# A change to a kernel

A Trainium2 kernel in Tile. Each change is traced through the code before it is run; then its result is given, and at the end why.

## The inputs

From the reference program:

~~~python
D_MODEL = 1024
BATCH = 1
SEQ = 1024
DEPTH = 1
DEC_BATCH = 8
DEC_SEQ = 8
PAST_LEN = 4096
PAGE_SIZE = 128
ATT_HEADS = 16
ATT_KV_HEADS = 4
ATT_GROUP = ATT_HEADS // ATT_KV_HEADS
HEAD_DIM = 64
ATT_WIDTH = ATT_HEADS * HEAD_DIM
KV_WIDTH = ATT_KV_HEADS * HEAD_DIM
WINDOW = 128
CACHE_WIN = min(WINDOW, PAST_LEN)
ROT_DIM = HEAD_DIM // 4
ROPE_THETA = 500000.0
SSM_HEADS = 16
SSM_HEAD_DIM = 64
SSM_WIDTH = SSM_HEADS * SSM_HEAD_DIM
SSM_GROUPS = 2
SSM_HPG = SSM_HEADS // SSM_GROUPS
SSM_GROUP_W = SSM_WIDTH // SSM_GROUPS
D_STATE = 128
CONV_W = 4
SSM_CHUNK = 128
CONV_DIM = SSM_WIDTH + 2 * SSM_GROUPS * D_STATE
MIX_WIDTH = ATT_WIDTH + SSM_WIDTH
IN_PROJ = ATT_WIDTH + 2 * KV_WIDTH + SSM_WIDTH + CONV_DIM + SSM_HEADS
SPLIT_IDX = [ATT_WIDTH, ATT_WIDTH + KV_WIDTH, ATT_WIDTH + 2 * KV_WIDTH,
             ATT_WIDTH + 2 * KV_WIDTH + SSM_WIDTH,
             ATT_WIDTH + 2 * KV_WIDTH + SSM_WIDTH + CONV_DIM]
FF_RAW = -(-8 * D_MODEL // 3)
EPS = 1e-6
def setup_inputs(seed: int = 0) -> dict:
    key = jax.random.key(seed)
    ks = jax.random.split(key, 24)
    def nrm(k, shape, scale):
        return jax.random.normal(k, shape, F32) * scale
    dt0 = jnp.exp(jax.random.uniform(ks[10], (DEPTH, SSM_HEADS), F32, math.log(1e-3), math.log(1e-1)))
    return {
        "x_prompt": nrm(ks[0], (BATCH, SEQ, D_MODEL), 1.0),
        "x_sample": nrm(ks[1], (DEC_BATCH, DEC_SEQ, D_MODEL), 1.0),
        "cache_k_win": nrm(ks[2], (DEPTH, DEC_BATCH, CACHE_WIN, ATT_KV_HEADS, HEAD_DIM), 1.0),
        "cache_v_win": nrm(ks[3], (DEPTH, DEC_BATCH, CACHE_WIN, ATT_KV_HEADS, HEAD_DIM), 1.0),
        "state_conv": nrm(ks[4], (DEPTH, DEC_BATCH, CONV_W - 1, CONV_DIM), 1.0),
        "state_ssm": nrm(ks[5], (DEPTH, DEC_BATCH, SSM_HEADS, SSM_HEAD_DIM, D_STATE), 0.1),
        "g_pre_mix": 1.0 + nrm(ks[6], (DEPTH, D_MODEL), 0.02),
        "w_in": nrm(ks[7], (DEPTH, D_MODEL, IN_PROJ), D_MODEL ** -0.5),
        "attn_sinks": nrm(ks[8], (DEPTH, ATT_HEADS), 1.0),
        "conv_w": nrm(ks[9], (DEPTH, CONV_W, CONV_DIM), CONV_W ** -0.5),
        "conv_b": nrm(ks[11], (DEPTH, CONV_DIM), 0.02),
        "dt_bias": dt0 + jnp.log(-jnp.expm1(-dt0)),
        "a_log": jnp.log(jax.random.uniform(ks[12], (DEPTH, SSM_HEADS), F32, 1.0, 16.0)),
        "d_skip": 1.0 + nrm(ks[13], (DEPTH, SSM_HEADS), 0.02),
        "g_ssm_out": 1.0 + nrm(ks[14], (DEPTH, SSM_WIDTH), 0.02),
        "w_out": nrm(ks[15], (DEPTH, MIX_WIDTH, D_MODEL), MIX_WIDTH ** -0.5),
        "g_post_mix": 1.0 + nrm(ks[16], (DEPTH, D_MODEL), 0.02),
        "g_pre_ffn": 1.0 + nrm(ks[17], (DEPTH, D_MODEL), 0.02),
        "w_gate": nrm(ks[18], (DEPTH, D_MODEL, D_FF), D_MODEL ** -0.5),
        "w_up": nrm(ks[19], (DEPTH, D_MODEL, D_FF), D_MODEL ** -0.5),
        "w_down": nrm(ks[20], (DEPTH, D_FF, D_MODEL), D_FF ** -0.5),
        "g_post_ffn": 1.0 + nrm(ks[21], (DEPTH, D_MODEL), 0.02),
    }
def setup_inputs(seed=0):
    import zlib
    import numpy as np
    out = dict(_drawn_inputs(seed))
    spreads = {}
    factors = {'attn_sinks': 23.313,
     'd_skip': 18.017,
     'g_ssm_out': 3.543,
     'g_post_mix': 3.479,
     'g_pre_ffn': 3.425,
     'g_post_ffn': 16.319}
    for name, (base, spread) in spreads.items():
        noise = np.random.default_rng([zlib.crc32(name.encode()), seed]).standard_normal(out[name].shape)
        drawn = base * np.exp(spread * noise) if base else spread * noise
        out[name] = __import__('jax').numpy.asarray(drawn.astype(out[name].dtype))
    for name, factor in factors.items():
        out[name] = (out[name] * factor).astype(out[name].dtype)
    return out
~~~

## The kernel

This version passes the check below. Parts that the changes do not touch are left out, as marked.

~~~python
import math
from contextlib import ExitStack
import numpy as np
import concourse.bass as bass
import concourse.tile as tile
from concourse import mybir
F32 = mybir.dt.float32
F32R = mybir.dt.float32r
AF = mybir.ActivationFunctionType
ALU = mybir.AluOpType
PSUM = bass.MemoryType.PSUM
DRAM = bass.MemoryType.DRAM
P = 128
DM = 1024
SEQ = 1024
NB = 8
NT = 8
NS = NB * NT
TOK = SEQ + NS
HD = 64
NFF = 22
EPS = 1e-6
CH = [(0, 384), (384, 384), (768, 320)]
FFG = [2, 3, 3, 3, 3, 3, 3, 2]
C_ID, C_MASK, C_CB, C_CBS, C_BLK, C_W = 0, 128, 512, 640, 704, 712
V_GPRE, V_CW, V_CB, V_DSK, V_GSSM, V_GPM, V_GPF, V_GPO, V_SINK, V_SINKS, V_W = (
    0, 8, 56, 68, 76, 84, 92, 100, 108, 124, 125)
def hybrid_layer(ctx, tc, A):
    nc = tc.nc
    v, s, g, t = nc.vector, nc.scalar, nc.gpsimd, nc.tensor
    dma = nc.sync.dma_start
    def pool(name, bufs=1, space=None):
# ... lines 33 to 38 stand in the diff
    sp = ctx.enter_context(pool("small"))
    dr = ctx.enter_context(pool("dram", space=DRAM))
    pp = ctx.enter_context(pool("psum", space=PSUM))
    def ps(tag, name):
        return pp.tile([P, 512], F32, tag=tag, name=name, bufs={"mm": 3, "s": 2, "t": 2, "o": 1}[tag])
    cst = cp.tile([P, C_W], F32, name="cst")
    vec = cp.tile([P, V_W], F32, name="vec")
    ones = cp.tile([P, P], F32, name="ones")
    g.memset(ones, 1.0)
    ident = cst[:, C_ID:C_ID + P]
    def xtile(c, name, dt=F32R):
        return xp.tile([P, 8, CH[c][1]], dt, tag="x", bufs=6, name=name)
    def stage(n, name):
        return sp.tile([P, n], F32, tag="st", bufs=4, name=name)
    def fr(x):
        return x.bitcast(F32)
    def on(e, f):
        (s.copy if e is s else e.tensor_copy)(*f)
    def load_w(src, K, M, name, wq=None):
        with tc.high_priority():
            raw = wp.tile([P, K, M], F32, tag="raw", bufs=4, name=name + "r")
            dma(raw, src)
            hi = (wq or wp).tile([P, K, M], F32R, tag="hi", bufs=3 if wq else 5, name=name + "h")
            lo = (wq or wp).tile([P, K, M], F32R, tag="lo", bufs=3 if wq else 5, name=name + "l")
            s.copy(hi, raw)
            g.tensor_sub(lo, raw, fr(hi))
        return hi, lo
    def load_w8(src, M, name, wq=None):
        out = []
# ... lines 68 to 81 stand in the diff
        r0 = sp.tile([P, n], F32, tag="rs_r", bufs=1, name=name + "r")
        s.activation(r0, mv, AF.Ln)
        s.activation(r0, r0, AF.Exp, scale=-0.5)
        v.tensor_mul(mv, mv, r0)
        v.scalar_tensor_tensor(mv, mv, -0.5, r0, ALU.mult, ALU.mult)
        R = sp.tile([P, n], F32, tag="rs_R", bufs=2, name=name + "R")
        v.scalar_tensor_tensor(R, mv, 1.5, r0, ALU.add, ALU.mult)
        return R
    q_scr = [dr.tile([P, 4, TOK], F32, name="q_scr%d" % p) for p in range(2)]
    k_scr = [dr.tile([P, TOK], F32, name="k_scr%d" % p) for p in range(2)]
    v_scr = [dr.tile([P, TOK], F32, name="v_scr%d" % p) for p in range(2)]
    z_scr = dr.tile([P, 8, TOK], F32, name="z_scr")
    x_scr = dr.tile([P, 8, TOK], F32, name="x_scr")
    y_scr = dr.tile([P, 8, TOK], F32, name="y_scr")
    x2_scr = dr.tile([P, 8, TOK], F32, name="x2_scr")
    ac_scr = dr.tile([16, TOK], F32, name="ac_scr")
    xh, xl = [], []
    with pool("norm") as tp:
        for c, (c0, n) in enumerate(CH):
# ... lines 101 to 109 left out
            ss = ps("o", "ss%d" % c)
# ... lines 111 to 116 left out
            R = rsqrt(ss[:, :n], n, 1.0 / DM, "rs%d" % c)
            h_, l_ = xtile(c, "xh%d" % c), xtile(c, "xl%d" % c)
            for k in range(8):
                e = v if k % 2 else g
                e.tensor_mul(xin[:, k, :], xin[:, k, :], R)
                gk = vec[:, V_GPRE + k:V_GPRE + k + 1]
                s.mul(h_[:, k, :], xin[:, k, :], gk)
                v.scalar_tensor_tensor(l_[:, k, :], xin[:, k, :], gk, fr(h_[:, k, :]), ALU.mult, ALU.subtract)
            xh.append(h_)
            xl.append(l_)
    def xs_of(c):
        return [(xh[c][:, k, :], xl[c][:, k, :]) for k in range(8)]
    def in_proj(i, evac, M=P):
# ... lines 130 to 136 stand in the diff
    bcp = mixp.enter_context(pool("bc"))
    BC = [bcp.tile([P, TOK], F32, name="bc%d" % i) for i in range(4)]
    ADT = bcp.tile([P, 9, 80], F32, name="ADT")
    with pool("dtp") as vp:
        u = vp.tile([16, TOK], F32, name="dt_u")
        e_ = vp.tile([16, TOK], F32, name="dt_e")
        w_ = vp.tile([16, TOK], F32, name="dt_w")
        AD = vp.tile([80, TOK], F32, name="AD")
        dtc = vp.tile([16, 2], F32, name="dtc")
        smk = vp.tile([16, TOK], F32, name="smk16")
# ... lines 147 to 153 stand in the diff
        v.tensor_scalar(w_, e_, 1.0, None, ALU.add)
        v.scalar_tensor_tensor(e_, w_, -1.0, e_, ALU.add, ALU.subtract)
        s.activation(w_, w_, AF.Ln)
        v.tensor_sub(w_, w_, e_)
        v.scalar_tensor_tensor(u, u, 0.0, w_, ALU.max, ALU.add)
        v.tensor_copy(AD[32:48], u)
        v.tensor_scalar(w_, u, dtc[:, 1:2], -1.0, ALU.mult, ALU.mult)
        v.tensor_tensor_scan(AD[0:16], smk, w_, 0.0, ALU.mult, ALU.add)
        dma(ac_scr, AD[0:16])
# ... lines 163 to 168 left out
        for c in range(9):
            nt = P if c < 8 else NS
            tp_ = ps("t", "adT")
            t.transpose(tp_[:nt, :80], AD[:, c * P:c * P + nt], cst[:80, C_ID:C_ID + 80])
            s.copy(ADT[:nt, c, :], tp_[:nt, :80])
    with pool("conv") as cvp:
# ... lines 175 to 179 left out
        def conv_tile(wi, ti, dst):
            buf = cvp.tile([P, SB + 88], F32, tag="cbuf", bufs=2, name="cbuf")
            g.memset(buf[:, 0:3], 0.0)
            sb = buf[:, SB:].rearrange("p (b t) -> p b t", b=NB)
            g.tensor_copy(sb[:, :, 0:3], cvs[:, ti])
            def ev(c, c0, n, o):
                m = min(n, SEQ - c0)
# ... lines 187 to 193 stand in the diff
            cw = V_CW + 4 * ti
            v.tensor_scalar(acc[:, :L], buf[:, 0:L], vec[:, cw:cw + 1], vec[:, V_CB + ti:V_CB + ti + 1], ALU.mult, ALU.add)
            for k in range(1, 4):
                v.scalar_tensor_tensor(acc[:, :L], buf[:, k:k + L], vec[:, cw + k:cw + k + 1], acc[:, :L], ALU.mult, ALU.add)
            s.activation(dst[:, :SEQ], acc[:, :SEQ], AF.Silu)
            s.activation(dst[:, SEQ:].rearrange("p (b t) -> p b t", b=NB),
                         acc[:, SB:].rearrange("p (b t) -> p b t", b=NB)[:, :, 0:8], AF.Silu)
        for i in range(4):
            conv_tile(12 + i, 8 + i, BC[i])
        for i in range(8):
            xo = cvp.tile([P, TOK], F32, tag="xo", bufs=2, name="xo")
            conv_tile(16 + i, i, xo)
            dma(x_scr[:, i, :], xo)
        dma(A["o_conv"], ncv)
    with pool("ssd") as sd, pool("rope") as rp:
# ... lines 209 to 302 stand in the diff
        dma(cosT, A["cos"])
        dma(sinT, A["sin"])
        def rope_evac(dst):
            def f(c, c0, n, o):
                a = rp.tile([P, n], F32, tag="ra", bufs=3, name="ra")
                s.copy(a, o)
                b = rp.tile([P, n], F32, tag="rb", bufs=3, name="rb")
                v.stream_shuffle(b, a, shuf)
                g.tensor_mul(b, b, sinT[:, c0:c0 + n])
                v.tensor_mul(a, a, cosT[:, c0:c0 + n])
                v.tensor_add(a, a, b)
                dma(dst[:, c0:c0 + n], a)
            return f
        def spill_evac(dst):
            def f(c, c0, n, o):
                a = stage(n, "stg")
# ... lines 319 to 330 stand in the diff
    def softmax(ap, mx, name, nh, nsk, sk, tile_w):
        nm = ap.tile([P, nh], F32, tag="nm", bufs=2, name=name + "nm")
        v.scalar_tensor_tensor(nm, mx, -0.125, nsk, ALU.mult, ALU.min)
        es = ap.tile([P, nh], F32, tag="es", bufs=2, name=name + "es")
        v.tensor_add(es, nm, sk)
        s.activation(es, es, AF.Exp)
        den = ap.tile([P, nh], F32, tag="den", bufs=2, name=name + "den")
        for h in range(nh):
            w = tile_w(h)
            s.activation(w, w, AF.Exp, bias=nm[:, h:h + 1], scale=0.125, accum_out=den[:, h:h + 1])
        v.tensor_add(den, den, es)
        v.reciprocal(den, den)
# ... lines 343 to 352 stand in the diff
        kd = ap.tile([P, 2, P], F32, tag="kd", bufs=2, name=nm + "k")
        for hh in range(2):
            dma(kd[HD * hh:HD * hh + HD], k_scr[p][:, b0:b0 + P].rearrange("(e f) t -> f e t", e=2))
        vb = ap.tile([P, P], F32, tag="vb", bufs=2, name=nm + "vb")
        dma(vb, v_scr[p][:, b0:b0 + P])
        vps = ps("t", nm + "vt")
# ... lines 359 to 418 stand in the diff
            dma(kvn[:, p, 0, :], k_scr[p][:, SEQ:])
            dma(kvn[:, p, 1, :], v_scr[p][:, SEQ:])
        nkv = ap.tile([NS, 2, 2 * P], F32, name="nkv")
        s0 = SEQ - CH[2][0]
        OS = [of[2][:, 4 * p:4 * p + 4, s0:].rearrange("p g (b t) -> p g b t", b=NB) for p in range(2)]
        for p in range(2):
            qs = ap.tile([P, 4, NS], F32, tag="qs", bufs=2, name="qs%d" % p)
            dma(qs, q_scr[p][:, :, SEQ:])
            g.memset(Qb[p], 0.0)
            for e in range(2):
                r = slice(HD * e, HD * e + HD)
                for gi in range(4):
                    o = (2 * p + e) * 32 + gi * 8
                    g.tensor_copy(Qb[p][r, :, o:o + 8], qs[r, gi, :].rearrange("p (b t) -> p b t", b=NB))
            for i in range(2):
                tp_ = ps("t", "nkvT")
                t.transpose(tp_[:NS, :P], kvn[:, p, i, :], ident)
                s.copy(nkv[:, i, p * P:p * P + P], tp_[:NS, :P])
        for i, o in enumerate((A["o_ks"], A["o_vs"])):
# ... lines 438 to 477 stand in the diff
        yt, zt = xtile(c, "yt%d" % c, F32), xtile(c, "zt%d" % c, F32)
        for gi in range(2):
            nm = "g%d_%d" % (c, gi)
            ks = slice(4 * gi, 4 * gi + 4)
            yg, zg = yt[:, ks, :], zt[:, ks, :]
            dma(yg, y_scr[:, ks, c0:c0 + n])
            dma(zg, z_scr[:, ks, c0:c0 + n])
            s.activation(zg, zg, AF.Silu)
            g.tensor_mul(yg, yg, zg)
# ... lines 487 to 492 stand in the diff
            for j in range(4):
                k = 4 * gi + j
                gk = vec[:, V_GSSM + k:V_GSSM + k + 1]
                v.tensor_mul(yt[:, k, :], yt[:, k, :], R)
                s.mul(h_[:, k, :], yt[:, k, :], gk)
                v.scalar_tensor_tensor(l_[:, k, :], yt[:, k, :], gk, fr(h_[:, k, :]), ALU.mult, ALU.subtract)
    def split_o(c):
        h_, l_ = xtile(c, "oh%d" % c), xtile(c, "ol%d" % c)
        for kk in range(4):
            ks = slice(2 * kk, 2 * kk + 2)
# ... lines 503 to 541 stand in the diff
            s.mul(h_[:, k, :], mt[:, k, :], gk)
            v.scalar_tensor_tensor(l_[:, k, :], mt[:, k, :], gk, fr(h_[:, k, :]), ALU.mult, ALU.subtract)
    fh, fl = [], []
    def up_chunk(ff, c, wg, wu, hi, lo):
# ... lines 546 to 584 stand in the diff
        for gi, G in enumerate(FFG):
            last = gi == len(FFG) - 1
            if gi > 0:
                th = fpool.tile([P, 3, TOK], F32R, tag="F", bufs=3, name="ffh%d" % gi)
                tl_ = (fp if gi % 2 else fpool).tile([P, 3, TOK], F32R, tag="F", bufs=1 if gi % 2 else 3, name="ffl%d" % gi)
                for i in range(G):
                    ff = ff0 + i
# ... lines 592 to 602 stand in the diff
                    else:
                        v.tensor_add(YP[m][:, c0:c0 + n], YP[m][:, c0:c0 + n], o[:, :n])
            if not last:
                for m in range(8):
                    hi, lo = load_w(A["w_d"][m][:, ff0:ff0 + G, :], G, P, "wd%d_%d" % (gi, m))
                    for c in range(3):
                        down(m, [(hi[:, k, :], lo[:, k, :]) for k in range(G)], c)
            else:
                ws = []
                for m2 in range(4):
                    with tc.high_priority():
                        raw = wp.tile([P, 2, G, P], F32, tag="raw", bufs=4, name="wlr%d" % m2)
                        for a in range(2):
                            dma(raw[:, a], A["w_d"][2 * m2 + a][:, ff0:ff0 + G, :])
                        hi = wp.tile([P, 2, G, P], F32R, tag="hi", bufs=5, name="wlh%d" % m2)
# ... lines 618 to 622 left out
                for c, (c0, n) in enumerate(CH):
                    x2 = xtile(c, "x2r%d" % c, F32)
                    dma(x2, x2_scr[:, :, c0:c0 + n])
                    ss = ps("o", "fin%d" % c)
# ... lines 627 to 631 left out
                    R = rsqrt(ss[:, :n], n, 1.0 / DM, "fin%d" % c)
# ... lines 633 to 641 left out
def _consts():
    f = np.float32
    ar = np.arange(P)
    cst = np.zeros((P, C_W), f)
# ... lines 646 to 675 left out
def _layout(x):
# ... lines 677 to 686 left out
    xs, bcm, dt = w[:, 2560:3584], w[:, 3584:4096], w[:, 4096:4112]
# ... lines 688 to 690 left out
    wa = wo[:1024].reshape(2, 2, 4, HD, DM).transpose(0, 2, 1, 3, 4).reshape(1024, DM)
# ... lines 692 to 695 left out
    vec = [cols(x["g_pre_mix"][0]),
# ... lines 697 to 702 left out
    ck, cv = x["cache_k_win"][0], x["cache_v_win"][0]
# ... lines 704 to 712 left out
    cv = r["o_conv"].transpose(2, 3, 1, 0).reshape(9, 3, 1536)
# ... lines 714 to 731 left out
    for n, sh in _OUTS.items():
# ... lines 733 to 737 left out
~~~

## The check

Each version is built for the chip and then run in the instruction-level simulator with its race detector on. The run must end, and the outputs must be finite and agree with the reference within bounds. A version can fail by a data race, a semaphore race, a deadlock, NaN or inf, wrong values, a read of memory that it has not written, or a refusal by the build. The simulator fills memory that was never written with NaN and refuses most reads of bytes that still belong to an earlier tile. Tile gives a tile its slot at its first write; tiles of one tag take their slots in the order in which the code first writes them, while other ready work may be reordered; a deadlock over slots is found when the kernel is built. The race detector takes semaphore waits and drains, with what follows from them, as order. Queue order serves between TensorE's matmuls and transposes, except in the row-tile case below; on another engine it does not order a compute instruction's write after an earlier compute instruction's read, whatever the distance. It also counts as data races, when nothing orders them, two engines on one PSUM bank and 32-partition quadrant, reads included; two matmuls from different row tiles of one tiling mode into one bank and quadrant; and two Pool instructions in which different Q7 cores both read or both write the same 16 partitions, the cores being counted from each operand's start partition. A wait on an engine's compute instruction covers its earlier compute instructions. Most reads of SBUF or PSUM bytes last written under another tensor's name are refused, padding included.

## Change 1, to the kernel above

~~~diff
--- before.py
+++ after.py
@@ -33,6 +33,7 @@
         if space is None:
             return tc.tile_pool(name=name, bufs=bufs)
         return tc.tile_pool(name=name, bufs=bufs, space=space)
+    ctx.enter_context(tc.manual_schedule(engines={mybir.EngineType.PE}))
     cp = ctx.enter_context(pool("const"))
     wp = ctx.enter_context(pool("ring"))
     xp = ctx.enter_context(pool("xc"))
@@ -68,14 +69,32 @@
         for j in range(2):
             out.append(load_w(src[:, 4 * j:4 * j + 4, :], 4, M, name + "_%d" % j, wq if j else None))
         return [(out[k // 4][0][:, k % 4, :], out[k // 4][1][:, k % 4, :]) for k in range(8)]
-    def gemm(out, ws, xs):
+    def gemm(out, ws, xs, step=3):
         n = len(ws)
+        cost = 0.0
         for k in range(n):
             wh, wl = ws[k]
             xh, xl = xs[k]
             t.matmul(out, lhsT=wh, rhs=xh, start=k == 0, stop=False)
             t.matmul(out, lhsT=wh, rhs=xl, start=False, stop=False)
             t.matmul(out, lhsT=wl, rhs=xh, start=False, stop=k == n - 1)
+            cost += 3 * out.shape[-1] / 2400.0
+            if k < n - 1 and k % step == step - 1:
+                yield cost
+                cost = 0.0
+        yield cost
+    def run(gen):
+        for _ in gen:
+            pass
+    def weave(mixer, filler):
+        credit = 0.0
+        for gap in mixer:
+            credit += gap
+            while credit > 0:
+                try:
+                    credit -= next(filler)
+                except StopIteration:
+                    break
     def rsqrt(src_ps, n, inv, name):
         mv = sp.tile([P, n], F32, tag="rs_v", bufs=1, name=name + "v")
         v.tensor_scalar(mv, src_ps, inv, EPS, ALU.mult, ALU.add)
@@ -130,7 +149,7 @@
         ws = load_w8(A["w_dt"] if i is None else A["w_in"][i], M, "wi_dt" if i is None else "wi%d" % i)
         for c, (c0, n) in enumerate(CH):
             o = ps("mm", "ip%s_%d" % (i, c))
-            gemm(o[:M, :n], ws, xs_of(c))
+            yield from gemm(o[:M, :n], ws, xs_of(c))
             with tc.high_priority():
                 evac(c, c0, n, o[:M, :n])
     mixp = ctx.enter_context(ExitStack())
@@ -147,7 +166,7 @@
         dma(dtc, A["dtc"])
         dma(smk, A["scanm"])
         g.memset(AD, 0.0)
-        in_proj(None, lambda c, c0, n, o: v.tensor_scalar(u[:, c0:c0 + n], o, dtc[:, 0:1], None, ALU.add), M=16)
+        run(in_proj(None, lambda c, c0, n, o: v.tensor_scalar(u[:, c0:c0 + n], o, dtc[:, 0:1], None, ALU.add), M=16))
         s.activation(dtc[:, 1:2], dtc[:, 1:2], AF.Exp)
         v.scalar_tensor_tensor(e_, u, -1.0, u, ALU.mult, ALU.min)
         s.activation(e_, e_, AF.Exp)
@@ -187,7 +206,7 @@
                 s.copy(buf[:, 3 + c0:3 + c0 + m], o[:, :m])
                 if m < n:
                     s.copy(sb[:, :, 3:], o[:, m:].rearrange("p (b t) -> p b t", b=NB))
-            in_proj(wi, ev)
+            run(in_proj(wi, ev))
             v.tensor_copy(ncv[:, ti, 0, :], buf[:, SEQ:SEQ + 3])
             v.tensor_copy(ncv[:, ti, 1:, :], sb[:, :, 8:11])
             acc = cvp.tile([P, SB + 88], F32, tag="cacc", bufs=2, name="cacc")
@@ -209,94 +228,119 @@
         hT = [None, None]
         def stile(shape, tag, bufs, name):
             return sd.tile(shape, F32, tag=tag, bufs=bufs, name=name)
-        for c in range(9):
+        def ssd_a(c, gi):
             smp = c == 8
             nt = NS if smp else P
             b0 = c * P
-            for gi in range(2):
-                nm = "d%d_%d" % (c, gi)
-                Bt, Ct = BC[gi], BC[2 + gi]
-                xb = stile([P, 4, nt], "xb", 2, nm + "xb")
-                dma(xb, x_scr[:, 4 * gi:4 * gi + 4, b0:b0 + nt])
-                ac = stile([P, 8, nt], "ac", 2, nm + "ac")
-                dma(ac, ac_scr[8 * gi:8 * gi + 8, b0:b0 + nt].partition_broadcast(P))
-                xps = ps("t", nm + "xT")
-                for j in range(4):
-                    t.transpose(xps[:nt, j * P:j * P + P], xb[:, j, :], ident)
-                x3 = xps[:nt].rearrange("p (h d) -> p h d", h=8)
-                xdt = stile([nt, 8, HD], "xdt", 2, nm + "xdt")
-                xtl = stile([nt, 8, HD], "xtl", 2, nm + "xtl")
-                v.tensor_mul(xdt, x3, ADT[:nt, c, 32 + 8 * gi:40 + 8 * gi].unsqueeze(2).broadcast_to([nt, 8, HD]))
-                v.tensor_mul(xtl, x3, ADT[:nt, c, 64 + 8 * gi:72 + 8 * gi].unsqueeze(2).broadcast_to([nt, 8, HD]))
-                bc = ps("t", nm + "bc")
-                t.transpose(bc[:nt, :P], Bt[:, b0:b0 + nt], ident)
-                t.matmul(bc[:nt, P:P + nt], lhsT=Bt[:, b0:b0 + nt], rhs=Ct[:, b0:b0 + nt], start=True, stop=True)
-                bt = stile([nt, P], "bt", 2, nm + "bt")
-                s.copy(bt, bc[:nt, :P])
-                cb = stile([nt, nt], "cb", 2, nm + "cb")
-                mcol = C_CBS if smp else C_CB
-                v.tensor_mul(cb, bc[:nt, P:P + nt], cst[:nt, mcol:mcol + nt])
-                W = stile([nt, 8, nt], "W", 2, nm + "W")
-                for h in range(8):
-                    v.tensor_scalar(W[:, h, :], ac[:nt, h, :], ADT[:nt, c, 8 * gi + h:8 * gi + h + 1], 0.0,
-                                    ALU.subtract, ALU.min)
-                s.activation(W, W, AF.Exp)
-                g.tensor_mul(W, W, cb.unsqueeze(1).broadcast_to([nt, 8, nt]))
-                YI = ps("s", nm + "YI")[:, :4 * nt].rearrange("p (j t) -> p j t", j=4)
-                for h in range(8):
-                    e = h % 2
-                    t.matmul(YI[HD * e:HD * e + HD, h // 2, :], lhsT=xdt[:, h, :], rhs=W[:, h, :], start=True, stop=True)
-                y = stile([P, 4, nt], "y", 2, nm + "y")
-                for j in range(4):
-                    d_ = vec[:, V_DSK + 4 * gi + j:V_DSK + 4 * gi + j + 1]
-                    v.scalar_tensor_tensor(y[:, j, :], xb[:, j, :], d_, YI[:, j, :], ALU.mult, ALU.add)
-                ends = stile([P, 8, NB if smp else 1], "ends", 2, nm + "en")
-                if smp:
-                    s.activation(ends, ac[:, :, 7::8], AF.Exp)
+            nm = "d%d_%d" % (c, gi)
+            Bt, Ct = BC[gi], BC[2 + gi]
+            xb = stile([P, 4, nt], "xb", 2, nm + "xb")
+            dma(xb, x_scr[:, 4 * gi:4 * gi + 4, b0:b0 + nt])
+            ac = stile([P, 8, nt], "ac", 2, nm + "ac")
+            dma(ac, ac_scr[8 * gi:8 * gi + 8, b0:b0 + nt].partition_broadcast(P))
+            xps = ps("t", nm + "xT")
+            for j in range(4):
+                t.transpose(xps[:nt, j * P:j * P + P], xb[:, j, :], ident)
+            x3 = xps[:nt].rearrange("p (h d) -> p h d", h=8)
+            xdt = stile([nt, 8, HD], "xdt", 2, nm + "xdt")
+            xtl = stile([nt, 8, HD], "xtl", 2, nm + "xtl")
+            v.tensor_mul(xdt, x3, ADT[:nt, c, 32 + 8 * gi:40 + 8 * gi].unsqueeze(2).broadcast_to([nt, 8, HD]))
+            v.tensor_mul(xtl, x3, ADT[:nt, c, 64 + 8 * gi:72 + 8 * gi].unsqueeze(2).broadcast_to([nt, 8, HD]))
+            bc = ps("t", nm + "bc")
+            t.transpose(bc[:nt, :P], Bt[:, b0:b0 + nt], ident)
+            t.matmul(bc[:nt, P:P + nt], lhsT=Bt[:, b0:b0 + nt], rhs=Ct[:, b0:b0 + nt], start=True, stop=True)
+            bt = stile([nt, P], "bt", 2, nm + "bt")
+            s.copy(bt, bc[:nt, :P])
+            cb = stile([nt, nt], "cb", 2, nm + "cb")
+            mcol = C_CBS if smp else C_CB
+            v.tensor_mul(cb, bc[:nt, P:P + nt], cst[:nt, mcol:mcol + nt])
+            W = stile([nt, 8, nt], "W", 2, nm + "W")
+            for h in range(8):
+                v.tensor_scalar(W[:, h, :], ac[:nt, h, :], ADT[:nt, c, 8 * gi + h:8 * gi + h + 1], 0.0,
+                                ALU.subtract, ALU.min)
+            s.activation(W, W, AF.Exp)
+            g.tensor_mul(W, W, cb.unsqueeze(1).broadcast_to([nt, 8, nt]))
+            ends = stile([P, 8, NB if smp else 1], "ends", 2, nm + "en")
+            s.activation(ends, ac[:, :, 7::8] if smp else ac[:, :, P - 1:P], AF.Exp)
+            E = None
+            if c > 0:
+                E = stile([P, 4, nt], "E", 2, nm + "E")
+                for e in range(2):
+                    s.activation(E[HD * e:HD * e + HD], ac[HD * e:HD * e + HD, e::2, :], AF.Exp)
+            Bb = None
+            if smp:
+                Bb = stile([NS, NB, P], "W", 2, nm + "Bb")
+                g.tensor_mul(Bb, bt.unsqueeze(1).broadcast_to([NS, NB, P]),
+                             cst[:NS, C_BLK:C_BLK + NB].unsqueeze(2).broadcast_to([NS, NB, P]))
+            return c, gi, xb, xdt, xtl, bt, W, ends, E, Bb
+        def ssd_b(st):
+            c, gi, xb, xdt, xtl, bt, W, ends, E, Bb = st
+            smp = c == 8
+            nt = NS if smp else P
+            b0 = c * P
+            nm = "d%d_%d" % (c, gi)
+            Ct = BC[2 + gi]
+            YI = ps("s", nm + "YI")[:, :4 * nt].rearrange("p (j t) -> p j t", j=4)
+            for h in range(8):
+                e = h % 2
+                t.matmul(YI[HD * e:HD * e + HD, h // 2, :], lhsT=xdt[:, h, :], rhs=W[:, h, :], start=True, stop=True)
+            y = stile([P, 4, nt], "y", 2, nm + "y")
+            for j in range(4):
+                d_ = vec[:, V_DSK + 4 * gi + j:V_DSK + 4 * gi + j + 1]
+                v.scalar_tensor_tensor(y[:, j, :], xb[:, j, :], d_, YI[:, j, :], ALU.mult, ALU.add)
+            x2d = xtl.rearrange("p h d -> p (h d)")
+            yield 1.5
+            if c > 0:
+                YX = ps("s", nm + "YX")[:, :4 * nt].rearrange("p (j t) -> p j t", j=4)
+            if not smp:
+                if c > 0:
+                    for j in range(4):
+                        t.matmul(YX[:, j, :], lhsT=hT[gi][:, j * P:j * P + P], rhs=Ct[:, b0:b0 + nt],
+                                 start=True, stop=True)
+                H = ps("o", nm + "H")
+                t.matmul(H, lhsT=bt, rhs=x2d, start=True, stop=True)
+                hn = stile([P, 512], "hp%d" % gi, 2, nm + "h")
+                if c > 0:
+                    g.tensor_mul(hn.rearrange("p (h d) -> p h d", h=8), hT[gi].rearrange("p (h d) -> p h d", h=8),
+                                 ends.broadcast_to([P, 8, HD]))
+                    v.tensor_add(hn, hn, H)
                 else:
-                    s.activation(ends, ac[:, :, P - 1:P], AF.Exp)
-                if c > 0:
-                    E = stile([P, 4, nt], "E", 2, nm + "E")
-                    for e in range(2):
-                        s.activation(E[HD * e:HD * e + HD], ac[HD * e:HD * e + HD, e::2, :], AF.Exp)
-                    YX = ps("s", nm + "YX")[:, :4 * nt].rearrange("p (j t) -> p j t", j=4)
-                if not smp:
+                    v.tensor_copy(hn, H)
+                hT[gi] = hn
+                if c == 7:
+                    dma(A["o_hp"][gi], hn)
+            else:
+                for b in range(NB):
+                    h0 = stile([P, 512], "h0", 2, nm + "h0")
+                    dma(h0, A["h0T"][gi, b])
+                    for j in range(4):
+                        t.matmul(YX[:, j, b * NT:b * NT + NT], lhsT=h0[:, j * P:j * P + P],
+                                 rhs=Ct[:, b0 + b * NT:b0 + b * NT + NT], start=True, stop=True)
                     H = ps("o", nm + "H")
-                    t.matmul(H, lhsT=bt, rhs=xtl.rearrange("p h d -> p (h d)"), start=True, stop=True)
-                    hn = stile([P, 512], "hp%d" % gi, 2, nm + "h")
-                    if c > 0:
-                        for j in range(4):
-                            t.matmul(YX[:, j, :], lhsT=hT[gi][:, j * P:j * P + P], rhs=Ct[:, b0:b0 + nt],
-                                     start=True, stop=True)
-                        g.tensor_mul(hn.rearrange("p (h d) -> p h d", h=8), hT[gi].rearrange("p (h d) -> p h d", h=8),
-                                     ends.broadcast_to([P, 8, HD]))
-                        v.tensor_add(hn, hn, H)
-                    else:
-                        v.tensor_copy(hn, H)
-                    hT[gi] = hn
-                    if c == 7:
-                        dma(A["o_hp"][gi], hn)
-                else:
-                    Bb = stile([NS, NB, P], "W", 2, nm + "Bb")
-                    g.tensor_mul(Bb, bt.unsqueeze(1).broadcast_to([NS, NB, P]),
-                                 cst[:NS, C_BLK:C_BLK + NB].unsqueeze(2).broadcast_to([NS, NB, P]))
-                    for b in range(NB):
-                        h0 = stile([P, 512], "h0", 2, nm + "h0")
-                        dma(h0, A["h0T"][gi, b])
-                        for j in range(4):
-                            t.matmul(YX[:, j, b * NT:b * NT + NT], lhsT=h0[:, j * P:j * P + P],
-                                     rhs=Ct[:, b0 + b * NT:b0 + b * NT + NT], start=True, stop=True)
-                        H = ps("o", nm + "H")
-                        t.matmul(H, lhsT=Bb[:, b, :], rhs=xtl.rearrange("p h d -> p (h d)"), start=True, stop=True)
-                        hn = stile([P, 512], "hs", 2, nm + "hs")
-                        g.tensor_mul(hn.rearrange("p (h d) -> p h d", h=8), h0.rearrange("p (h d) -> p h d", h=8),
-                                     ends[:, :, b:b + 1].broadcast_to([P, 8, HD]))
-                        v.tensor_add(hn, hn, H)
-                        dma(A["o_hs"][gi, b], hn)
-                if c > 0:
-                    v.tensor_mul(E, E, YX)
-                    g.tensor_add(y, y, E)
-                dma(y_scr[:, 4 * gi:4 * gi + 4, b0:b0 + nt], y)
+                    t.matmul(H, lhsT=Bb[:, b, :], rhs=x2d, start=True, stop=True)
+                    hn = stile([P, 512], "hs", 2, nm + "hs")
+                    g.tensor_mul(hn.rearrange("p (h d) -> p h d", h=8), h0.rearrange("p (h d) -> p h d", h=8),
+                                 ends[:, :, b:b + 1].broadcast_to([P, 8, HD]))
+                    v.tensor_add(hn, hn, H)
+                    dma(A["o_hs"][gi, b], hn)
+                    yield 0.6
+            if c > 0:
+                v.tensor_mul(E, E, YX)
+                g.tensor_add(y, y, E)
+            dma(y_scr[:, 4 * gi:4 * gi + 4, b0:b0 + nt], y)
+        def ssd():
+            yield 11.0
+            prev = None
+            for c in range(9):
+                for gi in range(2):
+                    st = ssd_a(c, gi)
+                    yield 2.5
+                    if prev is not None:
+                        yield from ssd_b(prev)
+                        yield 1.5
+                    prev = st
+            yield 4.0
+            yield from ssd_b(prev)
         shuf = list(range(8, 16)) + list(range(8)) + list(range(16, 32))
         cosT = rp.tile([P, TOK], F32, name="cosT")
         sinT = rp.tile([P, TOK], F32, name="sinT")
@@ -319,12 +363,16 @@
                 s.copy(a, o)
                 dma(dst[:, c0:c0 + n], a)
             return f
-        for p in range(2):
-            in_proj(2 * p, rope_evac(k_scr[p]))
-            in_proj(2 * p + 1, spill_evac(v_scr[p]))
-        for gi in range(4):
+        def kvq():
             for p in range(2):
-                in_proj(4 + 4 * p + gi, rope_evac(q_scr[p][:, gi, :]))
+                yield from in_proj(2 * p, rope_evac(k_scr[p]))
+                yield from in_proj(2 * p + 1, spill_evac(v_scr[p]))
+            for gi in range(4):
+                for p in range(2):
+                    yield from in_proj(4 + 4 * p + gi, rope_evac(q_scr[p][:, gi, :]))
+        f = kvq()
+        weave(ssd(), f)
+        run(f)
     mixp.close()
     fpool = ctx.enter_context(pool("fbuf"))
     of = [fpool.tile([P, 8, n], F32, tag="F", bufs=3, name="of%d" % c) for c, (c0, n) in enumerate(CH)]
@@ -343,10 +391,9 @@
         for h in range(nh):
             w = tile_w(h)
             v.tensor_scalar_mul(w, w, den[:, h:h + 1])
-    def block(ap, n, p, KW, vts):
+    def blk_a(ap, n, p, KW, vts):
         b0 = n * P
         slot = n % 2
-        nk = 2 if n else 1
         nm = "a%d_%d" % (n, p)
         qb = ap.tile([P, 4, P], F32, tag="qb", bufs=2, name=nm + "q")
         dma(qb, q_scr[p][:, :, b0:b0 + P])
@@ -359,60 +406,91 @@
         t.transpose(vps[:, :P], vb, ident)
         VT = ap.tile([P, P], F32, tag="VT%d" % p, bufs=3, name=nm + "V")
         s.copy(VT, vps[:, :P])
-        vts[p][slot] = VT
+        vts[p][n] = VT
         khi, klo = KW[:, 0, :, slot, :], KW[:, 1, :, slot, :]
         s.copy(khi, kd)
         v.tensor_sub(klo, kd, fr(khi))
-        Sms = [ap.tile([P, 4, 2 * P], F32, tag="Sm", bufs=3, name=nm + "S%d" % e) for e in range(2)]
+        Aqs = []
+        for e in range(2):
+            r = slice(HD * e, HD * e + HD)
+            ro = slice(HD * (1 - e), HD * (1 - e) + HD)
+            Aq = ap.tile([P, 4, P], F32R, tag="Aq", bufs=4, name=nm + "A")
+            s.copy(Aq[r], qb[r])
+            g.tensor_sub(Aq[ro], qb[r], fr(Aq[r]))
+            Aqs.append(Aq)
+        return Aqs
+    def blk_b(ap, n, p, KW, Aqs):
+        slot = n % 2
+        nk = 2 if n else 1
+        nm = "a%d_%d" % (n, p)
+        Sms = [ap.tile([P, 4, 2 * P], F32, tag="Sm", bufs=4, name=nm + "S%d" % e) for e in range(2)]
         mx = ap.tile([P, 8], F32, tag="mx", bufs=2, name=nm + "mx")
         mcol = C_MASK + (P if slot else 0)
         W = nk * P
         for e in range(2):
-            Sm = Sms[e]
-            r = slice(HD * e, HD * e + HD)
-            ro = slice(HD * (1 - e), HD * (1 - e) + HD)
-            Aq = ap.tile([P, 4, P], F32R, tag="Aq", bufs=2, name=nm + "A")
-            s.copy(Aq[r], qb[r])
-            g.tensor_sub(Aq[ro], qb[r], fr(Aq[r]))
             for g2 in range(2):
                 sq_ = ps("s", nm + "s").rearrange("p (a k) -> p a k", a=2)
                 for a in range(2):
                     gi = 2 * g2 + a
                     h = 4 * e + gi
                     for j in range(2):
-                        t.matmul(sq_[:, a, :W], lhsT=Aq[:, gi, :], rhs=KW[:, j, e, :nk, :].rearrange("p s k -> p (s k)"),
+                        t.matmul(sq_[:, a, :W], lhsT=Aqs[e][:, gi, :], rhs=KW[:, j, e, :nk, :].rearrange("p s k -> p (s k)"),
                                  start=j == 0, stop=j == 1)
-                    v.tensor_tensor_reduce(Sm[:, gi, :W], sq_[:, a, :W], cst[:, mcol:mcol + W],
+                    v.tensor_tensor_reduce(Sms[e][:, gi, :W], sq_[:, a, :W], cst[:, mcol:mcol + W],
                                            1.0, -3.0e38, ALU.add, ALU.max, mx[:, h:h + 1])
+                yield 0.7
         softmax(ap, mx, nm, 8, nsink[:, 8 * p:8 * p + 8], vec[:, V_SINK + 8 * p:V_SINK + 8 * p + 8],
                 lambda h: Sms[h // 4][:, h % 4, :W])
+        return Sms
+    def blk_c(ap, n, p, vts, Sms):
+        b0 = n * P
+        nk = 2 if n else 1
+        nm = "a%d_%d" % (n, p)
         op = ps("o", nm + "o")
         for kt in range(nk):
+            PTs = []
             for e in range(2):
                 tp_ = ps("t", nm + "t")
                 for gi in range(4):
                     t.transpose(tp_[:, gi * P:gi * P + P], Sms[e][:, gi, kt * P:kt * P + P], ident)
                 PT = ap.tile([P, 512], F32, tag="PT", bufs=3, name=nm + "PT")
                 on(s if e else v, (PT, tp_))
-                t.matmul(op[HD * e:HD * e + HD, :], lhsT=vts[p][kt][:, HD * e:HD * e + HD], rhs=PT,
+                PTs.append(PT)
+            yield 1.2
+            VT = vts[p][n if n % 2 == kt else n - 1]
+            for e in range(2):
+                t.matmul(op[HD * e:HD * e + HD, :], lhsT=VT[:, HD * e:HD * e + HD], rhs=PTs[e],
                          start=kt == 0, stop=kt == nk - 1)
         c = min(n // 3, 2)
         o0 = b0 - CH[c][0]
         s.copy(of[c][:, 4 * p:4 * p + 4, o0:o0 + P], op.rearrange("p (a q) -> p a q", a=4))
+        yield 1.0
     nsink = sp.tile([P, 17], F32, name="nsink")
     v.tensor_scalar_mul(nsink, vec[:, V_SINK:V_SINK + 17], -1.0)
     for p in range(2):
         dma(A["o_kp"][p], k_scr[p][:, SEQ - P:SEQ])
         dma(A["o_vp"][p], v_scr[p][:, SEQ - P:SEQ])
-    with pool("att") as ap:
+    def z_proj():
+        for i in range(8):
+            yield from in_proj(24 + i, spill_evac(z_scr[:, i, :]))
+    def attention(ap):
         KWs = [ap.tile([P, 2, 2, 2, P], F32R, name="KW%d" % p) for p in range(2)]
-        vts = [[None, None], [None, None]]
-        for n in range(8):
-            for p in range(2):
-                block(ap, n, p, KWs[p], vts)
-        for i in range(8):
-            in_proj(24 + i, spill_evac(z_scr[:, i, :]))
-    with pool("atts") as ap:
+        vts = [{}, {}]
+        blocks = [(n, p) for n in range(8) for p in range(2)]
+        yield 6.0
+        Aq = {blocks[0]: blk_a(ap, 0, 0, KWs[0], vts)}
+        Sm = {}
+        for i, (n, p) in enumerate(blocks):
+            yield 2.0
+            Sm[n, p] = yield from blk_b(ap, n, p, KWs[p], Aq.pop((n, p)))
+            if i + 1 < len(blocks):
+                n1, p1 = blocks[i + 1]
+                Aq[n1, p1] = blk_a(ap, n1, p1, KWs[p1], vts)
+            if i > 0:
+                yield from blk_c(ap, *blocks[i - 1], vts, Sm.pop(blocks[i - 1]))
+        yield 5.0
+        yield from blk_c(ap, *blocks[-1], vts, Sm.pop(blocks[-1]))
+    def att_sample(ap):
         Qb = [ap.tile([P, NB, P], F32, name="Qb%d" % p) for p in range(2)]
         kvn = ap.tile([P, 2, 2, NS], F32, name="kvn")
         for p in range(2):
@@ -438,40 +516,53 @@
             dma(o[:, 0:P - NT, :], (A["ck_nat"], A["cv_nat"])[i][:, NT:, :])
             for b in range(NB):
                 dma(o[b, P - NT:, :], nkv[b * NT:b * NT + NT, i, :])
+        prev = None
         for b in range(NB):
-            nm = "as%d" % b
-            ck = ap.tile([P, 2, P], F32, tag="ck", bufs=2, name=nm + "ck")
-            cv = ap.tile([P, 2 * P], F32, tag="cv", bufs=2, name=nm + "cv")
-            mk = ap.tile([P, 192], F32, tag="mk", bufs=2, name=nm + "mk")
-            dma(ck, A["ckT"][b])
-            dma(cv, A["cv_nat"][b])
-            dma(mk, A["smask"][b])
-            scs = ps("s", nm + "s")
-            for p in range(2):
-                t.matmul(scs[:, :P], lhsT=Qb[p][:, b, :], rhs=ck[:, p, :], start=p == 0, stop=p == 1)
-            for p in range(2):
-                t.matmul(scs[:, P:192], lhsT=Qb[p][:, b, :], rhs=kvn[:, p, 0, :], start=p == 0, stop=p == 1)
-            Ss = ap.tile([P, 192], F32, tag="Ss", bufs=2, name=nm + "S")
-            mx = ap.tile([P, 1], F32, tag="mxs", bufs=2, name=nm + "mx")
-            v.tensor_tensor_reduce(Ss, scs[:, :192], mk, 1.0, -3.0e38, ALU.add, ALU.max, mx)
-            softmax(ap, mx, nm, 1, nsink[:, 16:17], vec[:, V_SINKS:V_SINKS + 1], lambda h: Ss)
-            tp_ = ps("t", nm + "t")
-            t.transpose(tp_[:, :P], Ss[:, :P], ident)
-            t.transpose(tp_[:NS, P:2 * P], Ss[:, P:192], ident)
-            PT = ap.tile([P, 2 * P], F32, tag="PTs", bufs=2, name=nm + "PT")
-            s.copy(PT[:, :P], tp_[:, :P])
-            s.copy(PT[:NS, P:], tp_[:NS, P:2 * P])
-            op = ps("o", nm + "o")
-            for p in range(2):
-                t.matmul(op[:, p * 64:p * 64 + 64], lhsT=cv[:, p * P:p * P + P], rhs=PT[:, p * 64:p * 64 + 64],
-                         start=True, stop=False)
-                t.matmul(op[:, p * 64:p * 64 + 64], lhsT=nkv[:, 1, p * P:p * P + P],
-                         rhs=PT[:NS, P + p * 64:P + p * 64 + 64], start=False, stop=True)
-            for p in range(2):
-                for e in range(2):
-                    r = slice(HD * e, HD * e + HD)
-                    o0 = p * 64 + e * 32
-                    v.tensor_copy(OS[p][r, :, b, :], op[r, o0:o0 + 32].rearrange("p (g t) -> p g t", g=4))
+            st = smp_a(ap, b, Qb, kvn)
+            yield 2.0
+            if prev is not None:
+                smp_b(ap, *prev, nkv, OS)
+                yield 1.0
+            prev = (b,) + st
+        yield 3.0
+        smp_b(ap, *prev, nkv, OS)
+    def smp_a(ap, b, Qb, kvn):
+        nm = "as%d" % b
+        ck = ap.tile([P, 2, P], F32, tag="ck", bufs=2, name=nm + "ck")
+        cv = ap.tile([P, 2 * P], F32, tag="cv", bufs=2, name=nm + "cv")
+        mk = ap.tile([P, 192], F32, tag="mk", bufs=2, name=nm + "mk")
+        dma(ck, A["ckT"][b])
+        dma(cv, A["cv_nat"][b])
+        dma(mk, A["smask"][b])
+        scs = ps("s", nm + "s")
+        for p in range(2):
+            t.matmul(scs[:, :P], lhsT=Qb[p][:, b, :], rhs=ck[:, p, :], start=p == 0, stop=p == 1)
+        for p in range(2):
+            t.matmul(scs[:, P:192], lhsT=Qb[p][:, b, :], rhs=kvn[:, p, 0, :], start=p == 0, stop=p == 1)
+        Ss = ap.tile([P, 192], F32, tag="Ss", bufs=2, name=nm + "S")
+        mx = ap.tile([P, 1], F32, tag="mxs", bufs=2, name=nm + "mx")
+        v.tensor_tensor_reduce(Ss, scs[:, :192], mk, 1.0, -3.0e38, ALU.add, ALU.max, mx)
+        softmax(ap, mx, nm, 1, nsink[:, 16:17], vec[:, V_SINKS:V_SINKS + 1], lambda h: Ss)
+        return Ss, cv
+    def smp_b(ap, b, Ss, cv, nkv, OS):
+        nm = "as%d" % b
+        tp_ = ps("t", nm + "t")
+        t.transpose(tp_[:, :P], Ss[:, :P], ident)
+        t.transpose(tp_[:NS, P:2 * P], Ss[:, P:192], ident)
+        PT = ap.tile([P, 2 * P], F32, tag="PTs", bufs=2, name=nm + "PT")
+        s.copy(PT[:, :P], tp_[:, :P])
+        s.copy(PT[:NS, P:], tp_[:NS, P:2 * P])
+        op = ps("o", nm + "o")
+        for p in range(2):
+            t.matmul(op[:, p * 64:p * 64 + 64], lhsT=cv[:, p * P:p * P + P], rhs=PT[:, p * 64:p * 64 + 64],
+                     start=True, stop=False)
+            t.matmul(op[:, p * 64:p * 64 + 64], lhsT=nkv[:, 1, p * P:p * P + P],
+                     rhs=PT[:NS, P + p * 64:P + p * 64 + 64], start=False, stop=True)
+        for p in range(2):
+            for e in range(2):
+                r = slice(HD * e, HD * e + HD)
+                o0 = p * 64 + e * 32
+                v.tensor_copy(OS[p][r, :, b, :], op[r, o0:o0 + 32].rearrange("p (g t) -> p g t", g=4))
     def gate(c, hl):
         c0, n = CH[c]
         h_, l_ = hl
@@ -487,6 +578,7 @@
             s.activation(zg, yg, AF.Square)
             g.tensor_add(zg[:, 0:2, :], zg[:, 0:2, :], zg[:, 2:4, :])
             g.tensor_add(zg[:, 0, :], zg[:, 0, :], zg[:, 1, :])
+            yield 8.0
             ss = ps("o", nm + "ss")
             t.matmul(ss[:, :n], ones, zg[:, 0, :], start=True, stop=True)
             R = rsqrt(ss[:, :n], n, 1.0 / 512, nm)
@@ -503,39 +595,38 @@
             s.copy(h_[:, ks, :], of[c][:, ks, :])
             v.tensor_sub(l_[:, ks, :], of[c][:, ks, :], fr(h_[:, ks, :]))
         return h_, l_
-    def out_proj(c, sh, oh):
+    def out_proj(c, sh, oh, mt):
         n = CH[c][1]
-        mt = fpool.tile([P, 8, n], F32, tag="F", bufs=3, name="mix%d" % c)
         for m in range(8):
             o = ps("mm", "op%d_%d" % (m, c))
             wa = load_w8(A["w_oa"][m], P, "woa%d_%d" % (c, m))
             wb = load_w8(A["w_os"][m], P, "wos%d_%d" % (c, m))
             xa = [(oh[0][:, k, :], oh[1][:, k, :]) for k in range(8)]
             xb = [(sh[0][:, k, :], sh[1][:, k, :]) for k in range(8)]
-            gemm(o[:, :n], wa + wb, xa + xb)
+            yield from gemm(o[:, :n], wa + wb, xa + xb)
             with tc.high_priority():
                 s.copy(mt[:, m, :], o[:, :n])
-        return mt
     def chain(c, mt, kp, h_, l_):
         c0, n = CH[c]
         def sumsq(name):
-            ss = ps("o", name)
             acc = kp.tile([P, n], F32, tag="acc", bufs=2, name=name + "a")
             s.activation(acc, mt[:, 0, :], AF.Square)
             for k in range(1, 8):
                 sq = kp.tile([P, n], F32, tag="sq", bufs=2, name=name + "q")
                 s.activation(sq, mt[:, k, :], AF.Square)
                 g.tensor_add(acc, acc, sq)
+            yield 14.0
+            ss = ps("o", name)
             t.matmul(ss[:, :n], ones, acc, start=True, stop=True)
             return rsqrt(ss[:, :n], n, 1.0 / DM, name)
-        R = sumsq("pm%d" % c)
+        R = yield from sumsq("pm%d" % c)
         for k in range(8):
             xr = kp.tile([P, n], F32, tag="xr", bufs=3, name="xr")
             dma(xr, A["xT"][:, k, c0:c0 + n])
             v.tensor_mul(mt[:, k, :], mt[:, k, :], R)
             v.scalar_tensor_tensor(mt[:, k, :], mt[:, k, :], vec[:, V_GPM + k:V_GPM + k + 1], xr, ALU.mult, ALU.add)
             dma(x2_scr[:, k, c0:c0 + n], mt[:, k, :])
-        R = sumsq("pf%d" % c)
+        R = yield from sumsq("pf%d" % c)
         for k in range(8):
             (g if k % 2 else v).tensor_mul(mt[:, k, :], mt[:, k, :], R)
             gk = vec[:, V_GPF + k:V_GPF + k + 1]
@@ -546,39 +637,63 @@
         c0, n = CH[c]
         xs = [(fh[c][:, k, :], fl[c][:, k, :]) for k in range(8)]
         og = ps("mm", "og%d_%d" % (ff, c))
-        gemm(og[:, :n], wg, xs)
+        yield from gemm(og[:, :n], wg, xs)
         sg = stage(n, "sg")
         with tc.high_priority():
             s.activation(sg, og[:, :n], AF.Silu)
         ou = ps("s", "ou%d_%d" % (ff, c))
-        gemm(ou[:, :n], wu, xs)
+        yield from gemm(ou[:, :n], wu, xs)
         with tc.high_priority():
             v.tensor_mul(sg, sg, ou[:, :n])
             s.copy(hi[:, c0:c0 + n], sg)
             v.tensor_sub(lo[:, c0:c0 + n], sg, fr(hi[:, c0:c0 + n]))
-    s_hl = [None] * 3
-    s_hl[0] = (xtile(0, "sh0"), xtile(0, "sl0"))
-    gate(0, s_hl[0])
-    tl = []
+    s_hl, o_hl, mix = [None] * 3, [None] * 3, [None] * 3
+    def f_tiles(c):
+        mix[c] = fpool.tile([P, 8, CH[c][1]], F32, tag="F", bufs=3, name="mix%d" % c)
+    def op(c):
+        yield from out_proj(c, s_hl[c], o_hl[c], mix[c])
+    with pool("att") as ap:
+        zf = z_proj()
+        am = attention(ap)
+        weave(am, zf)
+        run(zf)
+        s_hl[0] = (xtile(0, "sh0"), xtile(0, "sl0"))
+        run(gate(0, s_hl[0]))
+    with pool("atts") as ap:
+        run(att_sample(ap))
     with pool("chain") as kp:
-        o_hl = split_o(0)
-        for c in range(3):
-            mt = out_proj(c, s_hl[c], o_hl)
-            if c < 2:
-                s_hl[c + 1] = ((kp if c == 0 else xp).tile([P, 8, CH[c + 1][1]], F32R, tag="x", bufs=2 if c == 0 else 6, name="sh%d" % (c + 1)),
-                               (kp if c == 0 else xp).tile([P, 8, CH[c + 1][1]], F32R, tag="x", bufs=2 if c == 0 else 6, name="sl%d" % (c + 1)))
-                gate(c + 1, s_hl[c + 1])
-                o_hl = split_o(c + 1)
+        o_hl[0] = split_o(0)
+        f_tiles(0)
+        run(op(0))
+        s_hl[1] = tuple(kp.tile([P, 8, CH[1][1]], F32R, tag="x", bufs=2, name="s1%d" % i) for i in range(2))
+        def ch(c):
             fh.append(xtile(c, "fh%d" % c))
             fl.append(xtile(c, "fl%d" % c))
-            chain(c, mt, kp, fh[c], fl[c])
+            yield from chain(c, mix[c], kp, fh[c], fl[c])
+        run(gate(1, s_hl[1]))
+        o_hl[1] = split_o(1)
+        f_tiles(1)
+        f = op(1)
+        weave(ch(0), f)
+        run(f)
+        s_hl[2] = (xtile(2, "sh2"), xtile(2, "sl2"))
+        run(gate(2, s_hl[2]))
+        o_hl[2] = split_o(2)
+        f_tiles(2)
+        f = op(2)
+        weave(ch(1), f)
+        run(f)
         th = fpool.tile([P, 3, TOK], F32R, tag="F", bufs=3, name="ffh0")
         tl_ = fpool.tile([P, 3, TOK], F32R, tag="F", bufs=3, name="ffl0")
         wq = [None, kp]
         w0 = [(load_w8(A["w_g"][i], P, "wg%d" % i, wq[i]), load_w8(A["w_u"][i], P, "wu%d" % i, wq[i])) for i in range(2)]
-        for c in range(3):
-            for i in range(2):
-                up_chunk(i, c, w0[i][0], w0[i][1], th[:, i, :], tl_[:, i, :])
+        def first_up():
+            for c in range(3):
+                for i in range(2):
+                    yield from up_chunk(i, c, w0[i][0], w0[i][1], th[:, i, :], tl_[:, i, :])
+        f = first_up()
+        weave(ch(2), f)
+        run(f)
     with pool("ffn") as fp:
         YP = [fp.tile([P, TOK], F32, name="YP%d" % m) for m in range(8)]
         ff0 = 0
@@ -592,11 +707,11 @@
                     wg = load_w8(A["w_g"][ff], P, "wg%d" % ff)
                     wu = load_w8(A["w_u"][ff], P, "wu%d" % ff)
                     for c in range(3):
-                        up_chunk(ff, c, wg, wu, th[:, i, :], tl_[:, i, :])
+                        run(up_chunk(ff, c, wg, wu, th[:, i, :], tl_[:, i, :]))
             def down(m, ws, c):
                 c0, n = CH[c]
                 o = ps("t", "od%d_%d_%d" % (gi, m, c))
-                gemm(o[:, :n], ws, [(th[:, i, c0:c0 + n], tl_[:, i, c0:c0 + n]) for i in range(G)])
+                run(gemm(o[:, :n], ws, [(th[:, i, c0:c0 + n], tl_[:, i, c0:c0 + n]) for i in range(G)]))
                 with tc.high_priority():
                     if gi == 0:
                         s.copy(YP[m][:, c0:c0 + n], o[:, :n])
~~~

### Trace

1. The hunks in order.
 - `tc.manual_schedule(engines={mybir.EngineType.PE})`: TensorE order.
 - `gemm` becomes a generator; `run` and `weave` are new; `in_proj` yields.
 - dt and conv callers wrapped in `run`.
 - SSD split into `ssd_a`/`ssd_b`, one stage ahead, tags xb, ac, W, E, PSUM t/s/o, woven with `kvq`.
 - Attention split into `blk_a/b/c`; Aq bufs 2 to 4, Sm 3 to 4, `vts` keyed by block; woven with `z_proj`.
 - Sample attention split into `smp_a`/`smp_b`.
 - `gate`, `out_proj`, `chain`, `up_chunk` yield.
 - The tail is reordered: `op(c)` woven with `ch(c-1)`, `first_up` with `ch(2)`; tags x, F, hi, lo, mm, s, st.

2. What does the first hunk fix? PE is named as manually scheduled, so TensorE instructions stay in the order in which the code emits them; other engines are still scheduled from ready work. Every slot wait that a PE instruction depends on must therefore be satisfiable without PE instructions that come later than it in emission order. The Trainium skill does not say how this call is built; its name and its use with `weave`'s hand interleaving give the reading.

3. `gemm` costs: n=384, 3*384/2400=0.48 per k; 8 k yield 1.44, 1.44, 0.96. Flags: start at k=0, stop at k=7. The yields fall between matmuls of one group; a filler holds its own bank, and other groups use other banks, so `start` clears no foreign bits. That matches the Trainium skill's PSUM page, where a first matmul clears one bank's quadrants only.

4. SSD slots. `ssd_a(i+1)` precedes `ssd_b(i)`; xb, ac, xdt, xtl, E have two slots, for i and i+1. Tag W at c=8: order W(7,0), W(7,1), W(8,0), Bb(8,0), W(8,1), Bb(8,1). Bb(8,0) needs W(7,1)'s slot, whose readers are the YI matmuls of `ssd_b(7,1)`, emitted after `ssd_a(8,0)`. Does PE stop before them? The PE work of `ssd_a(8,0)` is the xb transposes and the `bc` pair, none of which reads Bb; YI(7,1) runs and frees the slot. Then W(8,1) waits for YI(8,0), and the PE part of `ssd_a(8,1)` reads no W. No cycle. `hT[gi]` is set in `ssd_b(c-1,gi)` and read in `ssd_b(c,gi)`: emission order is right.

5. Attention. VT has 3 slots per p: `blk_a(n+1,p)` is written while `blk_c(n,p)` still reads n and n-1; three live. The choice `vts[p][n if n % 2 == kt else n - 1]` gives n=0: 0; n=1, kt=0: 0, kt=1: 1; n=7: 6, 7. KW slot (n+1)%2 is rewritten after `blk_b(n,p)`, whose matmuls come earlier on PE. Sm: blocks i-1 and i hold 4 of 4. Aq: 2+2 at most. PT: the fourth write waits for the first pair's matmul, already earlier on PE.

6. Space in att, in bytes: F 3*13056=39168; x 6*12288=73728; ring 4*2048+10*2048=28672; const 2848+512+512=3872; small 6144+1536+1536+3072+96=12384; att 8192+4096+2048+1024+3072+8192+16384+6144+256=49408. Sum 207232, against about 208 KiB: about 5,600 left, so it fits.

7. Tag x, six slots, in the tail. Live at `ch(1)`: fh0, fl0, sh2, sl2, oh2, ol2. fh1 must wait until `op(2)` ends, though its writes are emitted earlier. Does a PE instruction of `op(2)` or of `ch(1)` need fh1? `ch(1)`'s two sum matmuls come before the fh1 writes and read acc only; `op(2)` reads sh2/oh2 and weights. ACT and DVE may run other ready work. No cycle. F: mix0..2 have room once of0..2 are released, and ffh0/ffl0 once mix0/mix1 are released after `ch(0)`, `ch(1)`.

8. Could `first_up` reach c=2 before fh2 is emitted? `ch(2)` gives 14+14=28 of credit; four chunks (c=0,1; i=0,1) cost 4*7.68=30.72, and the overrun is at most 1.44, so at most 29.44 is emitted. c=2 begins after the chain is drained.

9. Weights of `first_up`. `load_w8` passes `wq if j else None`, so j=0 always goes to `wp`. With `wq = [None, kp]`, tag hi in `wp` receives g0j0, g0j1, u0j0, u0j1, g1j0, u1j0: six tiles. `bufs=3 if wq else 5` gives five. kp gets g1j1 and u1j1, 2 of 3. So u1j0 (and its lo) waits for one of the first five to be released, i.e. for all its readers.

10. When is one released? g0 is read by `up_chunk(0, c)` for c=0,1,2; its last reader is og0_2. u0's last reader is ou0_2; g1's is og1_2. The emitted PE order is og0_0, ou0_0, og1_0, ou1_0, og0_1, ou0_1, og1_1, ou1_1, og0_2, ... The first matmul of ou1_0 (k=0) reads u1j0.

11. Resolving that against the passing code, which has the same 6 and 5. There PE was free: tag mm order is og0_0, og1_0, og0_1, og1_1, og0_2, none of which needs u1, and "ou" lies in another tag, "s". Each og is drained by Silu into sg, tag st with 4 slots: after sg0_0 is freed, sg1_0, sg0_1, sg1_1, sg0_2 fill exactly four. So og0_2 could run ahead of ou1_0, g0 was released, and u1j0 got its slot.

12. With PE in emission order that escape is gone: ou1_0 waits for u1j0's hi; u1j0's first write waits for a slot; the earliest release, g0j0, waits for og0_2; og0_2 stands behind ou1_0 on PE. `weave` only inserts `ch(2)`'s sum matmuls between these and does not change their relative order. The cycle is closed on every schedule.

13. Other places: `op(c)` needs four hi tiles per m, within five; `in_proj` two; ffn `up_chunk` four per ff with c inner, released in order. `smp_a`/`smp_b`: ck, cv, Ss two slots, b and b-1. None closes a cycle.

14. Ranking: the hi/lo slot cycle at `first_up` is certain and is met when the kernel is built, before any simulation. No race or wrong value was found ahead of it. The forecast is a deadlock over slots, resting on the manual PE order being the emission order.

Verdict before the run: it deadlocks (chance of passing: 6 in 100).

### Result

The version deadlocked.

~~~text
DeadlockException: Deadlock detected!
Tile xr_9616 (needed by I-9617, InstDMACopy from kernel.py::625) is waiting for a slot of tag 'xr' (without tag= or offset=, a tile's tag is its name) of pool 'chain' (bufs=3); all of that tag's slots are held by xr_9601, xr_9606, xr_9611.
Tile wu1_0h_9454 (needed by I-9456, InstTensorCopy from kernel.py::64) is waiting for a slot of tag 'hi' of pool 'ring' (bufs=5); all of that tag's slots are held by wg0_0h_9418, wg0_1h_9424, wg1_0h_9442, wu0_0h_9430, wu0_1h_9436.
Tile wd0_3r_10030 (needed by I-10031, InstDMACopy from kernel.py::61) is waiting for a slot of tag 'raw' of pool 'ring' (bufs=4); all of that tag's slots are held by wd0_0r_9940, wd0_1r_9970, wd0_2r_10000, wu1_0r_9452.
If the tiles on a line above must be live at the same time, raise bufs= for their tag or give some of them another tag.
  line 849, in kernel: with _tile.TileContext(nc) as tc, ExitStack() as ctx:
~~~

## Trying a fix

Steps 9 to 12 found it: `wu1_0h_9454` is the sixth `hi` tile of `ring` (bufs=5), held by `wg0_0h` to `wu0_1h`. The `xr` and `raw` lines follow from it. A home for u1's first half is needed; `chain` has a third `hi`/`lo` slot.

~~~diff
--- before.py
+++ after.py
@@ -65,8 +65,8 @@
             g.tensor_sub(lo, raw, fr(hi))
         return hi, lo
-    def load_w8(src, M, name, wq=None):
+    def load_w8(src, M, name, wq=None, wa=None):
         out = []
         for j in range(2):
-            out.append(load_w(src[:, 4 * j:4 * j + 4, :], 4, M, name + "_%d" % j, wq if j else None))
+            out.append(load_w(src[:, 4 * j:4 * j + 4, :], 4, M, name + "_%d" % j, wq if j else wa))
         return [(out[k // 4][0][:, k % 4, :], out[k // 4][1][:, k % 4, :]) for k in range(8)]
     def gemm(out, ws, xs, step=3):
@@ -687,5 +687,5 @@
         tl_ = fpool.tile([P, 3, TOK], F32R, tag="F", bufs=3, name="ffl0")
         wq = [None, kp]
-        w0 = [(load_w8(A["w_g"][i], P, "wg%d" % i, wq[i]), load_w8(A["w_u"][i], P, "wu%d" % i, wq[i])) for i in range(2)]
+        w0 = [(load_w8(A["w_g"][i], P, "wg%d" % i, wq[i]), load_w8(A["w_u"][i], P, "wu%d" % i, wq[i], wq[i])) for i in range(2)]
         def first_up():
             for c in range(3):
~~~

`ring` then holds g0, u0 and the first half of g1, five of five; `chain` holds g1's second half and both halves of u1, three of three. Every weight of `first_up` is resident without a release. The third slots were already declared, so the reserved space should not grow; by count the pools of that phase come to 208800 bytes of about 208 KiB. The remaining risk is a race or a second slot wait in the reordered tail, which the build never reached. Chance of passing: 84 in 100.

The patched version passed the check.

The run confirms that the build now orders every instruction and that the outputs pass; the patched version was not run on a chip. The try's sum of 208800 bytes does not come out of the printed tiles: the pools outside `att` in step 6 take 157824, and `chain` takes 24576 for x, 3072 each for acc and sq, 4608 for xr and 12288 for hi and lo, together 205440 bytes of about 208 KiB. The conclusion that the space fits stands. The patch cures the fault for the check: the first half of u1 gets a slot that `chain` had already reserved, no order is added, and the weave and the manual TensorE order stay. It gives up nothing of the change, and the printed code shows no other place to mend.

## Why change 1 failed

The rule: an engine held in emission order may not meet an instruction whose tile needs a slot that only later instructions of that engine can free. It comes from the `manual_schedule` line, the `bufs` counts and the message.

What protected these lines before was the free order of TensorE. The passing kernel had the same six tiles for five slots, but og0_2 could run ahead of ou1_0 and release the weights of g0.

The `xr` and `raw` lines likely follow from the same cycle. The first 14.0 of credit emits 14.40 of filler, so the matmul of pm2 stands behind the start of ou1_0.

On a chip. The build stops while the instructions are being ordered, so no program exists and nothing reaches a chip.

The trace in hindsight. Steps 9 to 12 decided it, and the reported cycle and the pass of the patched version bear them out. Recounted and found to hold: the yields of 1.44, 1.44 and 0.96, a chunk of 7.68, at most 29.44 emitted under 28 of credit, and the att space of 207232 bytes, which leaves about 5,600. Step 2 rested on a reading of `manual_schedule` from its name; the cycle agrees with it. Step 11's account of the free order in the passing kernel is sound by the slots and agrees with that kernel's pass, but its schedule is not printed. The trace did not foresee the `xr` and `raw` lines, which are likely consequences. It named no second fault, and the pass of the patched version agrees with that.

To carry over. When an engine's order becomes fixed by emission, count for each tag the tiles whose last readers lie later in that order, and check that no instruction needs one more tile than `bufs` before the first release. Slot counts that passed under free reordering must be counted again.
